# A change to a kernel

A Trainium2 kernel in raw Bass. Each change is traced through the code before it is run; then its result is given, and at the end why.

## The inputs

From the reference program:

~~~python
D_MODEL = 1024
BATCH = 1
SEQ = 512
DEPTH = 1
DEC_BATCH = 8
DEC_SEQ = 1
PAST_LEN = 512
PAGE_SIZE = 128
HEAD_DIM = 64
HEADS_PER_GROUP = 4
DIL_GROUPS = ((128, 1), (512, 4), (2048, 16))
N_ATT_GROUPS = len(DIL_GROUPS)
ATT_WIDTH = N_ATT_GROUPS * HEADS_PER_GROUP * HEAD_DIM
ATT_OUT = HEADS_PER_GROUP * HEAD_DIM
QBLOCK = 128
POOL_WINDOWS = (2, 4, 8, 16)
N_POOL_GROUPS = len(POOL_WINDOWS)
POOL_WIDTH = D_MODEL // 2
POOL_GROUP = POOL_WIDTH // N_POOL_GROUPS
POOL_BUF = max(POOL_WINDOWS) - 1
SSM_WIDTH = D_MODEL // 2
SSM_GROUP_CH = 16
SSM_GROUPS = SSM_WIDTH // SSM_GROUP_CH
SSM_STATE = 64
N_BRANCH = 3
IN_COLS = 3 * ATT_WIDTH + POOL_WIDTH + SSM_WIDTH + N_BRANCH * D_MODEL
SPLIT_POINTS = (ATT_WIDTH, 2 * ATT_WIDTH, 3 * ATT_WIDTH,
                3 * ATT_WIDTH + POOL_WIDTH, 3 * ATT_WIDTH + POOL_WIDTH + SSM_WIDTH)
D_FF = ((8 * D_MODEL + 3 * 256 - 1) // (3 * 256)) * 256
ALPHA = (2 * DEPTH) ** 0.25
BETA = (8 * DEPTH) ** -0.25
LN_EPS = 1e-5
~~~

The reference program's inputs, by name, type and shape:

~~~text
x_prompt: float32 [1, 512, 1024]
x_sample: float32 [8, 1, 1024]
cache_k_w128: float32 [1, 8, 128, 4, 64]
cache_v_w128: float32 [1, 8, 128, 4, 64]
cache_k_w512: float32 [1, 8, 512, 4, 64]
cache_v_w512: float32 [1, 8, 512, 4, 64]
cache_k_w2048: float32 [1, 8, 512, 4, 64]
cache_v_w2048: float32 [1, 8, 512, 4, 64]
state_pool: float32 [1, 8, 15, 512]
state_ssm_re: float32 [1, 8, 32, 64]
state_ssm_im: float32 [1, 8, 32, 64]
w_in: float32 [1, 1024, 6400]
pool_w: float32 [1, 4, 128, 128]
pool_scale: float32 [1, 512]
ssm_lambda_re: float32 [1, 32, 64]
ssm_lambda_im: float32 [1, 32, 64]
ssm_b_re: float32 [1, 32, 64, 16]
ssm_b_im: float32 [1, 32, 64, 16]
ssm_c_re: float32 [1, 32, 16, 64]
ssm_c_im: float32 [1, 32, 16, 64]
ssm_d: float32 [1, 512]
ssm_log_step: float32 [1, 32]
ssm_w_glu: float32 [1, 512, 512]
w_br_att: float32 [1, 256, 1024]
w_br_pool: float32 [1, 512, 1024]
w_br_ssm: float32 [1, 512, 1024]
w_out: float32 [1, 1024, 1024]
ln1_g: float32 [1, 1024]
ln1_b: float32 [1, 1024]
ffn_w_gate: float32 [1, 1024, 2816]
ffn_w_up: float32 [1, 1024, 2816]
ffn_w_down: float32 [1, 2816, 1024]
ln2_g: float32 [1, 1024]
ln2_b: float32 [1, 1024]
~~~

## The kernel

This version passes the check below. Parts that the changes do not touch are left out, as marked.

~~~python
import math
from contextlib import ExitStack
import numpy as np
import concourse.bass as bass
from concourse import mybir
F32 = mybir.dt.float32
F32R = mybir.dt.float32r
I32 = mybir.dt.int32
ALU = mybir.AluOpType
ACT = mybir.ActivationFunctionType
AX = mybir.AxisListType
P = 128
D = 1024
SEQ, DEC = 512, 8
T = SEQ + DEC
HALF = T // 2
KD = D // P
# ... lines 18 to 22 left out
DILATION = (1, 4, 16)
PAST = 512
BACK = 128
POOL_W = (2, 4, 8, 16)
# ... lines 27 to 32 left out
EPS = 1e-5
BIG = 1e30
ROUND = 1.5 * 2.0 ** 23
SLOPE = [[2.0 ** (-8.0 * (4 * g + h + 1) / 12) for h in range(HEADS)] for g in range(N_GROUPS)]
PAN_SSM, PAN_POOL, PAN_POOLG, PAN_POOLB, PAN_QKV = 0, 4, 8, 16, 24
PAN_GLU, PAN_SSMBR, PAN_ATTG, PAN_ATTB, PAN_OUT = 42, 46, 62, 70, 72
PAN_FF, PAN_DOWN, PAN_END = 80, 124, 156
OUT_ATTB, OUT_OUT = PAN_ATTB, PAN_ATTB + 8
READ_FF = (OUT_OUT + 4) // 2
DOWN_K = (6, 6, 5, 5)
RAW, RING = 2, 4
POOL_ADDS = (0, 1, 2)
STACK = {9: (0, [0]), 10: (0, [1]), 11: (0, [2]), 12: (0, [3]), 13: (1, [0]), 14: (1, [1]), 15: (1, [2]), 16: (1, [3]),
         17: (2, [0, 1]), 18: (2, [2, 3]), 19: (3, [0]), 20: (3, [1]), 21: (3, [2]), 22: (3, [3])}
SP_LAG = 6
LOOK = 3
def panel_blocks(p):
    if PAN_POOLB <= p < PAN_QKV or PAN_GLU <= p < PAN_SSMBR:
        return 4
    if PAN_SSMBR <= p < PAN_ATTG:
        return 8 if p % 2 == 0 else 4
    if p >= PAN_DOWN:
        return DOWN_K[(p - PAN_DOWN) % 4]
    return 8
def qkv_panel(p):
    n = p - PAN_QKV
# ... lines 59 to 68 stand in the diff
    45: [("gated", 0), ("gated", 1)], 53: ["decode_consts"],
}
ATT_STEPS = [(h, i) for h in range(HEADS) for i in reversed(range(NT))]
def keys_of(g, i):
    return [kt for kt in range(NT) if kt <= i and (g or kt >= i - 1)]
def quads_of(n):
    blocks = [(g, kt) for g in range(N_GROUPS) for kt in keys_of(g, ATT_STEPS[n][1])]
    return [blocks[m:m + 4] for m in range(0, len(blocks), 4)]
def inner_steps():
    out = {}
    slots = [(p, k) for p in range(PAN_QKV + 9, PAN_ATTB) for k in range(panel_blocks(p))]
    where = 0
    for hc in range(2):
        if hc:
            where = slots.index((PAN_GLU, 0))
        parts = [[("v_tokens", hc, i)] for i in range(NT)] + [[("k_tokens", hc, i)] for i in range(NT)]
        steps = range(8 * hc, 8 * hc + 8)
        for n in list(steps) + [None]:
            before = None if n == steps[0] else (steps[-1] if n is None else n - 1)
            lead = [] if before is None else [("normalise", before)]
            if n is not None:
                parts += [lead + [("scores", n, 0)], [("scores", n, 1)], [("scores", n, 2)], []]
                lead = [("exp", n)]
            if before is not None:
                m = len(quads_of(before))
                if n is None:
# ... lines 95 to 109 left out
    at = slots.index((PAN_DEC + 2, 0))
# ... lines 111 to 118 left out
def build(nc, ins, outs):
# ... lines 120 to 128 left out
    with ctx:
        ctx.enter_context(nc.allow_non_contiguous_dma(reason="per-feature vectors: one element per partition"))
        place = [((nc.sbuf_base + 31) // 32) * 32]
        def at(name, shape, dt, offset=None):
            size = 4 * int(np.prod(shape[1:]))
            where = place[0] if offset is None else offset
            if offset is None:
                place[0] += (size + 31) // 32 * 32
            return nc.alloc_sbuf_tensor_at(name, shape, dt, offset=where)
        def region(size):
            where = place[0]
            place[0] += (size + 31) // 32 * 32
# ... lines 141 to 147 left out
        r_z = region(4 * KD * T)
        z = at("z", [P, KD, T], F32, r_z)
# ... lines 150 to 154 left out
        rcnt = at("rcnt", [P, 4, 16], F32)
# ... lines 156 to 158 left out
        sc32 = at("sc32", [32, 3 * P], F32, r_dec + 1024)
        dist32 = at("dist32", [32, 3 * P], F32)
        small = at("small", [P, 64], F32)
        pt32 = at("pt32", [P, 3, 32], F32, r_dec + 2560)
        diag32 = at("diag32", [32, 3, 32], F32, r_dec + 2944)
        s32 = at("s32", [P, 3, 32], F32, r_dec + 3328)
        stage_dec = at("stage_dec", [32, 512], F32)
        ln1g, ln1b, ln2g, ln2b = (vecs[:, 8 * n:8 * n + 8] for n in range(4))
        pscale, dskip = vecs[:, 32:36], vecs[:, 36:40]
        dexp = at("dexp", [P, 3, 2, 3, 32], F32, r_dec + 3712)
        hfin = at("hfin", [P, 2, 36], F32)
        rotk = at("rotk", [P, 6, 2, 16], F32)
        oldsum = at("oldsum", [P, 4, DEC], F32)
        ein1 = at("ein1", [P, 2, 4, NC], F32)
        dec01 = at("dec01", [P, 4, NC], F32)
        r1, r2, r3 = region(36096), region(18432), region(16640)
        r_u, r_y, r4 = region(8320), region(8320), region(23840)
        assert place[0] <= nc.sbuf_usable_end, place[0]
        xtok = at("xtok", [P, NT, D], F32, r2)
        xstok = at("xstok", [DEC, D], F32, r3)
        bp = at("bp", [P, 2, 4, CH, 32], F32, r1)
        bt = [at(f"bt{n}", [P, 4, 2, P], F32, r1 + 8192 + 4096 * n) for n in range(2)]
        cp = [at(f"cp{m}", [P, CH + 1, 2, 4, 32], F32, (r1 + 16384, r3)[m]) for m in range(2)]
        kbd = [at(f"kbd{m}", [P, CH, P], F32, (r1 + 25600, r3 + 9216)[m]) for m in range(2)]
        bpc = tg[:, :, :].rearrange("p a b -> p (a b)")[:, 0:CH * P].rearrange("p (k n q c) -> p k n q c", k=CH, n=2, q=4)
# ... lines 184 to 190 stand in the diff
        poolw = at("poolw", [P, 4, P], F32, r3 + 13312)
        upool = at("upool", [P, 4, 16 + T], F32, r4)
        ein = [at("ein0", [P, 2, 4, NC], F32, r4 + 8704), ein1]
        dec0 = [at("dec00", [P, 4, NC], F32, r4 + 10752), dec01]
        vsb = at("vsb", [P, 4, 2 * 72], F32, r4 + 11776)
        wrot = at("wrot", [P, 2, 4, NC], F32, r4 + 14080)
        grot = at("grot", [P, 2, 4, NC], F32, r4 + 16128)
        hst = at("hst", [P, 2, 4, 73], F32, r4 + 18176)
        st_out = at("st_out", [36, 2, P], F32, r4 + 20512)
        bbar = at("bbar", [P, 2, 16, 16], F32, r_y)
        cc = at("cc", [P, 2, 16, 16], F32, r_y + 2048)
        h0 = at("h0", [P, 2, DEC, 16], F32, r_y + 4096)
        par = at("par", [P, 34, 16], F32, r_y + 5120)
        braw = at("braw", [P, 2, 16, 16], F32, r1 + 16384)
        craw = at("craw", [P, 2, 4, 2, E], F32, r1 + 18432)
        h0raw = at("h0raw", [P, 2, P], F32, r1 + 22528)
        lrow = at("lrow", [16, 3, P], F32, r1 + 23552)
        srow = at("srow", [16, 2], F32, r1 + 25088)
        u_ssm = at("u_ssm", [P, 4, T], F32, r_u)
        yp_hi = at("yp_hi", [P, 4, T], F32R, r2)
        yp_lo = at("yp_lo", [P, 4, T], F32R, r2 + 8320)
        ys_hi = at("ys_hi", [P, 4, T], F32R, r3)
        ys_lo = at("ys_lo", [P, 4, T], F32R, r3 + 8320)
        q_t = at("q_t", [P, 2, 3, T], F32, r1)
        k_t = at("k_t", [P, 2, 3, T], F32, r1 + 12480)
# ... lines 216 to 222 left out
        cbuf = [at(f"cbuf{n}", [P, DEC, 256], F32, b) for n, b in enumerate((r1, r1 + 8192, r1 + 16384, r4, r4 + 8192))]
# ... lines 224 to 250 left out
        def sem(name):
            if name not in sems:
                sems[name] = ctx.enter_context(nc.semaphore(name))
            return sems[name]
# ... lines 255 to 265 left out
        def panel_source(p):
            if p < PAN_POOL:
                return v_in[:, :, COL_SSM + P * p:COL_SSM + P * (p + 1)]
            if p < PAN_POOLG:
                c = COL_POOL + P * (p - PAN_POOL)
                return v_in[:, :, c:c + P]
            if p < PAN_POOLB:
                c = COL_GATE + D + P * (p - PAN_POOLG)
# ... lines 274 to 290 left out
        def _(sp):
            def load(p, slot, src, blocks, wait, rows_of=None):
# ... lines 293 to 295 left out
                sp.dma_start(dst, src).then_inc(raw_full[slot], 16)
            sent = {}
            def store(dst, src, name):
                sent[name] = sent.get(name, 0) + 16
                sp.dma_start(dst, src).then_inc(sem(name), 16)
# ... lines 301 to 307 left out
            for n, (b, c, h) in enumerate(((b_re, c_re, ssm_re), (b_im, c_im, ssm_im))):
# ... lines 309 to 312 left out
            for dst, src in loads:
                sp.dma_start(dst, src).then_inc(par_in, 16)
# ... lines 315 to 319 left out
            for n, vec in enumerate((ln1_g, ln1_b, ln2_g, ln2_b)):
                loads.append((vecs[:, 8 * n:8 * n + 8], vec[0].rearrange("(k p) -> p k", p=P)))
            for dst, src in loads:
                sp.dma_start(dst, src).then_inc(vec_in, 16)
# ... lines 324 to 336 left out
            def cache_load(n):
                g, cache = n % 3, (cache_k, cache_v)[n // 3]
                keys, step = (P, DILATION[g]) if g < 2 else (PAST // DILATION[2], DILATION[2])
                src = cache[g][0].rearrange("b (r s) h e -> r s b (h e)", s=step)[:, 0]
                sp.dma_start(cbuf[n][0:keys, :, :], src).then_inc(sem(f"cache_in{n}"), 16)
            for p in range(RAW, PAN_OUT):
                load(p, p % RAW, panel_source(p), panel_blocks(p), p - RAW + 1, 2 if p >= PAN_ATTB else None)
                for step in AFTER.get(p - SP_LAG, []) + [x for k in range(8) for x in INNER.get((p - SP_LAG, k), [])]:
                    if step[0] == "ssm_out":
                        ct = step[1]
                        sp.wait_ge(sem("state_staged"), ct + 1)
                        for n, (prompt, sample) in enumerate(((ssmre_p, ssmre_s), (ssmim_p, ssmim_s))):
# ... lines 349 to 352 left out
                    if step == "pool_old":
# ... lines 354 to 356 left out
                    if step[0] in ("v_tokens", "k_tokens"):
                        name, hc, i = step
# ... lines 359 to 388 left out
            for n, vec in enumerate((ln2_g, ln2_b)):
                sp.dma_start(gb[:, n, :], vec[0].unsqueeze(0).broadcast_to([P, D])).then_inc(sem("gb_in"), 16)
            with sp.Fori(0, KF) as i:
                for j, view in enumerate((v_gate, v_up)):
                    load(None, j, view[:, :, bass.ds(i * P, P)], 8, i * 2 + (PAN_FF + j - RAW + 1))
            with sp.Fori(0, KD) as i:
                k0 = 0
                for j, blocks in enumerate(DOWN_K):
# ... lines 397 to 410 left out
        def _(pool):
            count = [0]
            def link(ins):
                count[0] += 1
                ins.then_inc(sem("pool_seq"), 1)
                pool.wait_ge(sem("pool_seq"), count[0])
            def lo(slot, raw_slot, blocks, n):
                pool.wait_ge(hi_done, n + 1)
                nc.gpsimd.tensor_tensor(w_lo[:, slot, 0:blocks * P], raw[:, raw_slot, 0:blocks * P],
                                        w_hi[:, slot, 0:blocks * P].bitcast(F32), ALU.subtract).then_inc(lo_done, 1)
            nc.gpsimd.memset(ones[:, :], 1.0).then_inc(consts, 1)
            pool.wait_ge(consts, 1)
            nc.gpsimd.affine_select(out=ident[:, :], in_=ones[:, :], compare_op=ALU.is_equal, fill=0.0, base=0,
                                    pattern=[[-1, P]], channel_multiplier=1).then_inc(consts, 1)
            for p in range(2):
                lo(p % RING, p % RAW, panel_blocks(p), p)
            for g, w in enumerate(POOL_W):
                link(nc.gpsimd.affine_select(out=wsel[:, g, :], in_=ones[:, 0:DEC], compare_op=ALU.is_ge, fill=0.0,
                                             base=-(PBUF - w + 1), pattern=[[-PBUF, DEC]], channel_multiplier=1))
                link(nc.gpsimd.affine_select(out=wsel[:, g, :], in_=wsel[:, g, :], compare_op=ALU.is_ge, fill=0.0,
                                             base=PBUF - 1, pattern=[[PBUF, DEC]], channel_multiplier=-1))
            link(nc.gpsimd.iota(rcnt[:, 0, :], pattern=[[1, 16]], base=1, channel_multiplier=0,
                                allow_small_or_imprecise_dtypes=True))
            link(nc.gpsimd.iota(dist32[:, 0:128], pattern=[[-1, P]], base=P, channel_multiplier=0,
                                allow_small_or_imprecise_dtypes=True))
            link(nc.gpsimd.iota(dist32[:, 128:256], pattern=[[-4, P]], base=4 * P, channel_multiplier=0,
                                allow_small_or_imprecise_dtypes=True))
            nc.gpsimd.iota(dist32[:, 256:288], pattern=[[-16, 32]], base=512, channel_multiplier=0,
                           allow_small_or_imprecise_dtypes=True).then_inc(consts, 1)
            def bias_tables():
                pool.wait_ge(sem("state_turned"), 4)
                pool.wait_ge(sem("pool_split"), 4)
                link(nc.gpsimd.iota(tdi[:, :], pattern=[[-1, 512]], base=384, channel_multiplier=1))
                link(nc.gpsimd.iota(td[:, 1, :], pattern=[[-1, 512]], base=384, channel_multiplier=1,
                                    allow_small_or_imprecise_dtypes=True))
                link(nc.gpsimd.affine_select(out=td[:, 1, :], in_=td[:, 1, :], compare_op=ALU.is_ge, fill=BIG,
                                             base=384, pattern=[[-1, 512]], channel_multiplier=1))
# ... lines 448 to 458 stand in the diff
                pool.wait_ge(sem("x1_high"), c + 1)
                nc.gpsimd.tensor_tensor(x_lo[:, c, :], z[:, c, :], x_hi[:, c, :].bitcast(F32), ALU.subtract
                                        ).then_inc(sem("x1_split"), 1)
            lo(LOOK % RING, LOOK % RAW, 8, PAN_FF + LOOK)
            with pool.Fori(0, KF // 2 - 1) as i:
                for j in range(4):
                    lo((PAN_FF + j) % RING, j % RAW, 8, i * 4 + (PAN_FF + 4 + j))
            with pool.Fori(0, KD) as i:
                for j in range(4):
                    lo((PAN_DOWN + j) % RING, j % RAW, DOWN_K[j], i * 4 + (PAN_DOWN + j))
            for n, t in enumerate(POOL_ADDS):
                pool.wait_ge(sem("y_scaled"), t + 1)
                nc.gpsimd.tensor_tensor(ztok[:, t, :], ztok[:, t, :], gb[:, 1, :], ALU.add).then_inc(sem("y_added_pool"), 1)
        @block.tensor
        def _(pe):
            mm = nc.tensor.matmul
            def tr(out, in_):
                n = in_.partition_size()
                return nc.tensor.transpose(out, in_, ident[0:n, 0:n])
            def multiply(slot, blocks, hi, lo, out_pair, k0=0, first=True, last=True, inner=None,
                         ready=None, middle=None):
                for k in range(blocks):
                    if ready is not None:
                        pe.wait_ge(ready, k + 1)
                    wh, wl = (w[:, slot, P * k:P * k + P] for w in (w_hi, w_lo))
                    for m, (w, x) in enumerate(((wh, hi), (wh, lo), (wl, hi))):
# ... lines 485 to 487 left out
                    if inner is not None:
                        if k == blocks - 1:
                            ins.then_inc(panel_done, 1)
                        for step in INNER.get((inner, k), []):
                            run(step)
# ... lines 493 to 525 left out
            def ssm_prep(ct):
                m = ct % 2
                pe.wait_ge(sem("spread"), ct + 1)
                if ct == 0:
                    pe.wait_ge(sem("par_read"), 3)
                    pe.wait_ge(sem("psum_old_read"), 1)
# ... lines 532 to 546 left out
            def lag_kernels(ct):
# ... lines 548 to 554 left out
            def ssm_in(ct):
# ... lines 556 to 564 left out
            def ssm_out(ct):
# ... lines 566 to 592 left out
            def pool_old():
# ... lines 594 to 596 left out
                pe.wait_ge(drained[0], PAN_POOLG // 2)
                pe.wait_ge(drained[1], PAN_POOLG // 2)
# ... lines 599 to 602 left out
                for g in range(4):
                    ins = tr(ps[0:PBUF + DEC, 5, P * g:P * g + P], upool[:, g, 16 + SEQ - PBUF:16 + T])
                ins.then_inc(sem("pool_turned"), 1)
            def pool_mix():
                for g in range(4):
                    pe.wait_ge(sem("diff_done"), g + 1)
# ... lines 609 to 614 left out
                    for h in range(2):
                        ins = mm(ps[:, 4 + 2 * (g % 2) + h, 0:HALF], poolw[:, g, :],
                                 upool[:, g, 16 + HALF * h:16 + HALF * (h + 1)], start=True, stop=True)
                    ins.then_inc(sem("pool_mixed"), 1)
            def v_tokens(hc, i):
# ... lines 620 to 629 left out
            def k_tokens(hc, i):
                pe.wait_ge(sem("v_tokens"), NT * hc + i + 1)
# ... lines 632 to 699 left out
            def probs(n, m):
# ... lines 701 to 708 left out
                if m < len(quads):
                    for j, _ in enumerate(quads[m]):
# ... lines 711 to 713 left out
                if m >= 1:
                    if m == 1 and n >= 1:
                        pe.wait_ge(sem("o_split"), n)
                    for j, (g, kt) in enumerate(quads[m - 1]):
# ... lines 718 to 721 left out
            todo = {"turn_params": turn_params, "ssm_prep": ssm_prep, "ssm_in": ssm_in, "ssm_out": ssm_out,
                    "lag_kernels": lag_kernels,
                    "pool_old": pool_old, "pool_mix": pool_mix, "v_tokens": v_tokens, "k_tokens": k_tokens,
# ... lines 725 to 727 left out
            def run(step):
                name, args = (step[0], step[1:]) if isinstance(step, tuple) else (step, ())
                if name in todo:
                    todo[name](*args)
            for step in AFTER[-1]:
                run(step)
            pe.wait_ge(sem("x_split"), NT + 1)
            for p in range(PAN_ATTB):
# ... lines 736 to 747 left out
                for step in AFTER.get(p, []):
                    run(step)
            pe.wait_ge(sem("decode_done"), 1)
            for p in range(PAN_ATTB, PAN_OUT):
                pe.wait_ge(lo_done, p + 1)
                for o in range(4):
                    n = OUT_ATTB + 4 * (p - PAN_ATTB) + o
                    pe.wait_ge(drained[n % 2], n // 2)
                    for k in range(2):
                        wh, wl = (w[:, p % RING, 512 * k + P * o:512 * k + P * o + P] for w in (w_hi, w_lo))
                        for m, (w, x) in enumerate(((wh, ya_hi), (wh, ya_lo), (wl, ya_hi))):
# ... lines 759 to 795 left out
            def turn(o, read, free):
# ... lines 797 to 801 left out
            def down_turn(i, first):
                for o in range(2):
                    k0 = 0
                    for j, blocks in enumerate(DOWN_K):
# ... lines 806 to 812 left out
                        if j == 0 and o == 1:
                            turn(0, i * 1 + (READ_FF + KF // 2 + 1), i * 1 + (FF_READS + KF // 2))
                        if j == 0 and o == 0 and not first:
                            turn(1, i * 1 + (READ_FF + KF // 2), i * 1 + (FF_READS + KF // 2 - 1))
# ... lines 817 to 819 left out
            turn(1, READ_FF + KF // 2 + KD // 2, FF_READS + KF // 2 + KD // 2 - 1)
        @block.scalar
        def _(act):
            A = nc.scalar.activation
            def hi(slot, raw_slot, blocks, n, turn, used=None):
                act.wait_ge(raw_full[raw_slot], turn)
# ... lines 826 to 834 left out
            for i in range(NT):
                act.wait_ge(sem("x_turned"), i + 1)
                A(x_hi[:, :, P * i:P * i + P], ps[:, 2 * i:2 * i + 2, :].rearrange("p b (c t) -> p (b c) t", t=P), ACT.Copy
                  ).then_inc(sem("x_high"), 1)
            act.wait_ge(sem("x_turned"), NT + 1)
            A(x_hi[:, :, SEQ:T], ps[:, 0, 0:DEC * KD].rearrange("p (c b) -> p c b", b=DEC), ACT.Copy).then_inc(sem("x_high"), 1)
            for p in range(2):
                hi_static(p)
            hi_static(2)
            def params():
                act.wait_ge(sem("angle_done"), 1)
                A(par[:, 6, :], par[:, 4, :], ACT.Sin).then_inc(sem("sin_done"), 1)
                A(par[:, 7, :], par[:, 5, :], ACT.Sin).then_inc(sem("sin_done"), 1)
            def evacuate(p):
                if p >= PAN_ATTB or PAN_POOLB <= p < PAN_QKV:
                    return
                act.wait_ge(panel_done, p + 1)
                b = 2 * (p % 2)
                if p < PAN_POOL:
                    u = u_ssm[:, p, 0:SEQ].rearrange("p (s c) -> p c s", s=CH)
                    A(u[:, 0:32, :], ps[:, b, 0:256].rearrange("p (c s) -> p c s", s=CH), ACT.Copy)
                    A(u[:, 32, 0:4], ps[:, b, 256:260], ACT.Copy)
                    A(u[:, 32, 4:8], ps[:, b + 1, 0:4], ACT.Copy)
                    A(u[:, 33:64, :], ps[:, b + 1, 4:252].rearrange("p (c s) -> p c s", s=CH), ACT.Copy)
                    A(u_ssm[:, p, SEQ:T], ps[:, b + 1, 252:260], ACT.Copy).then_inc(drained[p % 2], 1)
# ... lines 860 to 865 stand in the diff
                        for hc in range(2):
                            act.wait_ge(sem(f"v_tokens_sent{hc}"), 16 * 9)
                            act.wait_ge(sem(f"k_tokens_sent{hc}"), 16 * 9)
                    A(rows(tga[:, p - PAN_ATTG, :]), pair(p % 2), ACT.Tanh, scale=0.5).then_inc(drained[p % 2], 1)
                elif p >= PAN_SSMBR:
                    if p % 2 == 0:
                        if p in (PAN_SSMBR, PAN_SSMBR + 2):
                            act.wait_ge(sem("glu_used"), 4)
                        else:
                            act.wait_ge(drained[1], (p - 3) // 2 + 1)
                        A(rows(tg[:, (p - PAN_SSMBR) // 2 % 2, :]), pair(0), ACT.Tanh, scale=0.5).then_inc(drained[0], 1)
                elif p < PAN_GLU:
                    kind, g, hc = qkv_panel(p)
                    if p == PAN_QKV:
                        act.wait_ge(sem("y_formed"), 4)
                    if kind == 2 and hc == 1 and g == 0:
                        act.wait_ge(sem("v_turned"), NT)
                        act.wait_ge(sem("decode_kept"), 3)
                    dst = (q_t[:, hc, g, :], k_t[:, hc, g, :], v_t[:, g, :])[kind]
                    A(rows(dst), pair(p % 2), ACT.Copy).then_inc(drained[p % 2], 1)
                else:
                    n = p - PAN_GLU
                    if n >= 2:
                        act.wait_ge(sem("glu_used"), n - 1)
                    A(rows(tg[:, n % 2, :]), pair(p % 2), ACT.Tanh, scale=0.5).then_inc(drained[p % 2], 1)
            def expand(ct):
# ... lines 892 to 903 left out
            def ssm_prep(ct):
# ... lines 905 to 910 left out
            def ssm_in(ct):
# ... lines 912 to 915 left out
            def ssm_out(ct):
# ... lines 917 to 935 left out
            def pool_old():
                act.wait_ge(sem("pool_turned"), 1)
                A(stage_dec[0:PBUF + DEC, :], ps[0:PBUF + DEC, 5, :], ACT.Copy).then_inc(sem("pool_staged"), 1)
            def pool_mix():
# ... lines 940 to 942 left out
            def v_tokens(hc, i):
                act.wait_ge(sem("v_turned"), NT * hc + i + 1)
                A(v_tok[:, i, :, P * hc:P * hc + P], ps[:, 4 + i, 0:384].rearrange("p (g c) -> p g c", g=3),
                  ACT.Copy).then_inc(sem("v_tokens"), 1)
# ... lines 947 to 958 left out
            def decode_softmax():
                act.wait_ge(sem("s32_done"), 1)
                A(sc32[:, 0:291], sc32[:, 0:291], ACT.Exp, bias=small[0:32, 1:2], scale=0.125,
                  accum_out=small[0:32, 2:3]).then_inc(sem("e32_done"), 1)
# ... lines 963 to 971 left out
            def exp(n):
                act.wait_ge(sem("max_done"), n + 1)
                cols = P * sum(len(quad) for quad in quads_of(n))
                A(sc[:, n % 2, 0:cols], sc[:, n % 2, 0:cols], ACT.Exp, bias=small[:, 8 + n % 2:9 + n % 2], scale=0.125,
                  accum_out=small[:, 10 + n % 2:11 + n % 2]).then_inc(sem("exp_done"), 1)
# ... lines 977 to 992 left out
            todo = {"expand": expand, "ssm_prep": ssm_prep, "ssm_in": ssm_in, "ssm_out": ssm_out,
                    "v_tokens": v_tokens, "k_tokens": k_tokens, "exp": exp, "probs": probs, "gelu": gelu, "params": params, "pool_old": pool_old, "pool_mix": pool_mix,
                    "gelu_split": gelu_split, "gated": gated, "decode_rep": decode_rep, "decode_softmax": lambda _: decode_softmax(),
                    "decode_out": lambda _: decode_out()}
            def run(step):
                name, args = (step[0], step[1:]) if isinstance(step, tuple) else (step, ())
                if name in todo:
                    todo[name](*args)
            for step in AFTER[-1]:
                run(step)
            for p in range(PAN_OUT):
                hi_static(p + LOOK)
                for k in range(panel_blocks(p)):
                    for step in INNER.get((p, k), []):
                        run(step)
# ... lines 1008 to 1012 left out
                for step in AFTER.get(p, []):
                    run(step)
# ... lines 1015 to 1028 left out
            A(lnr[:, L_STD, :], lnr[:, L_VAR, :], ACT.Sqrt, bias=small[:, 48:49]).then_inc(sem("std_done"), 1)
# ... lines 1030 to 1081 left out
            A(rn[:, 0, :], mv[:, :, 1], ACT.Sqrt, bias=small[:, 48:49]).then_inc(sem("std2_done"), 1)
# ... lines 1083 to 1087 left out
        def _(dve):
# ... lines 1089 to 1091 left out
            def link(ins):
                count[0] += 1
                ins.then_inc(sem("dve_seq"), 1)
                dve.wait_ge(sem("dve_seq"), count[0])
            def tell(ins, name):
                told[name] = told.get(name, 0) + 1
                ins.then_inc(sem(name), 1)
                dve.wait_ge(sem(name), told[name])
            def cmul(out_r, out_i, a, s_r, s_i, conj, u, w, part):
                tt = V.tensor_tensor
                tt(u, a, s_r, ALU.mult)
                link(tt(w, a, s_i, ALU.mult))
                tt(out_r, part(u, 0), part(w, 1), ALU.add if conj else ALU.subtract)
                link(tt(out_i, part(u, 1), part(w, 0), ALU.subtract if conj else ALU.add))
            for i in range(NT):
                dve.wait_ge(sem("x_high"), i + 1)
                tell(V.tensor_tensor(x_lo[:, :, P * i:P * i + P], ps[:, 2 * i:2 * i + 2, :].rearrange("p b (c t) -> p (b c) t", t=P),
                                     x_hi[:, :, P * i:P * i + P].bitcast(F32), ALU.subtract), "x_split")
            dve.wait_ge(sem("x_high"), NT + 1)
            tell(V.tensor_tensor(x_lo[:, :, SEQ:T], ps[:, 0, 0:DEC * KD].rearrange("p (c b) -> p c b", b=DEC),
                                 x_hi[:, :, SEQ:T].bitcast(F32), ALU.subtract), "x_split")
# ... lines 1113 to 1120 left out
            def turn_params():
# ... lines 1122 to 1124 left out
                for n in range(2):
                    src = ps[:, 5 + n, :].rearrange("p (a g h) -> p a g h", g=2, h=16)
                    for g in range(2):
                        r = slice(64 * g, 64 * g + 64)
                        ins = V.tensor_scalar(cc[r, n, :, :], src[r, :, g, :], (1.0, -1.0)[n], None, ALU.mult)
# ... lines 1130 to 1139 left out
            def params():
                def ts(out, a, s1, s2, o1, o2):
                    link(V.tensor_scalar(v(out), v(a), s1, s2, o1, o2))
                def tt(out, a, b, op):
                    link(V.tensor_tensor(v(out), v(a), v(b), op))
                def stt(out, a, s, b, o1, o2):
                    link(V.scalar_tensor_tensor(v(out), v(a), s, v(b), o1, o2))
                def exp(out, a):
# ... lines 1148 to 1150 left out
                    stt(TMP2, TMP, -0.693359375, a, ALU.mult, ALU.add)
                    stt(TMP2, TMP, 2.12194440e-4, TMP2, ALU.mult, ALU.add)
                    ts(TMP3, TMP2, 1 / 5040.0, None, ALU.mult, ALU.bypass)
                    for f in (720.0, 120.0, 24.0, 6.0, 2.0, 1.0):
                        stt(TMP3, TMP3, 1 / f, TMP2, ALU.add, ALU.mult)
                    link(V.tensor_scalar(v(KI).bitcast(I32), v(TMP), 127.0, 2.0 ** 23, ALU.add, ALU.mult))
                    stt(out, TMP3, 1.0, KI, ALU.add, ALU.mult)
                exp(ST, ST)
                tt(MAG, LR, ST, ALU.mult)
                exp(MAG, MAG)
                tt(TH, LI, ST, ALU.mult)
# ... lines 1162 to 1166 left out
                stt(RED, TMP, -c1, TH, ALU.mult, ALU.add)
                stt(RED, TMP, -c2, RED, ALU.mult, ALU.add)
                stt(RED, TMP, -c3, RED, ALU.mult, ALU.add)
# ... lines 1170 to 1172 left out
                tt(TMP, SHALF, SHALF, ALU.mult)
                ts(COS, TMP, -2.0, 1.0, ALU.mult, ALU.add)
                tt(LBR, MAG, COS, ALU.mult)
                tt(LBI, MAG, SIN, ALU.mult)
# ... lines 1177 to 1179 left out
                tt(TMP, LR, LR, ALU.mult)
                tt(TMP2, LI, LI, ALU.mult)
                tt(TMP, TMP, TMP2, ALU.add)
                link(V.reciprocal(v(TMP), v(TMP)))
                tt(CFR, CFR, TMP, ALU.mult)
                tt(CFI, CFI, TMP, ALU.mult)
                for a, b in ((LBR, L2R), (L2R, L4R), (L4R, L8R)):
                    cmul_par(b, a, a, False)
                for a, b in ((MAG, A8), (A8, A8), (A8, A8)):
                    tt(b, a, a, ALU.mult)
# ... lines 1190 to 1194 left out
                w1, w2 = (x[:, 0:512].rearrange("p (n a h) -> p n a h", n=2, a=16) for x in (t1, t2))
# ... lines 1196 to 1203 left out
            def unit_square():
                def tt(out, a, b, op):
                    link(V.tensor_tensor(v(out), v(a), v(b), op))
                both = par[:, PR:PR + 2, :]
                V.tensor_tensor(par[:, TMP:TMP + 2, :], both, both, ALU.mult)
                tt(TMP3, PR, PI, ALU.mult)
                V.tensor_tensor(v(PR), v(TMP), v(TMP2), ALU.subtract)
                link(V.tensor_scalar(v(PI), v(TMP3), 2.0, None, ALU.mult))
                link(V.tensor_tensor(par[:, TMP:TMP + 2, :], both, both, ALU.mult))
                tt(TMP, TMP, TMP2, ALU.add)
                link(V.tensor_scalar(v(TMP), v(TMP), -0.5, 1.5, ALU.mult, ALU.add))
                link(V.tensor_tensor(both, both, v(TMP).unsqueeze(1).broadcast_to([P, 2, 16]), ALU.mult))
            def powers(ct):
# ... lines 1217 to 1226 left out
                for a, conj, top in ((bpc, False, CH), (cpc, True, CH + 1)):
                    for k, name in ((1, LBR), (2, L2R), (4, L4R), (8, L8R)):
# ... lines 1229 to 1231 left out
                        w1, w2 = (x[:, 0:128 * c].rearrange("p (k q c) -> p k q c", q=4, c=16) for x in (t1, t2))
# ... lines 1233 to 1239 left out
                for k in range(6):
                    c = 1 << k
                    s_r, s_i = (rotk[:, k, n, aq].unsqueeze(1).unsqueeze(3).broadcast_to([P, 2, 4, c]) for n in range(2))
                    w1, w2 = (x[:, 0:8 * c].rearrange("p (n q c) -> p n q c", n=2, q=4) for x in (t1, t2))
# ... lines 1244 to 1247 left out
            def lag_kernels(ct):
# ... lines 1249 to 1257 left out
            def scan(ct):
# ... lines 1259 to 1262 left out
                w1, w2 = (x[:, 0:8 * NC].rearrange("p (n q c) -> p n q c", n=2, q=4) for x in (t1, t2))
# ... lines 1264 to 1273 left out
                for n in range(2):
                    L = (LBR, LBI)[n]
                    d = (t1, t2)[n][:, 0:64].rearrange("p (n b q) -> p n b q", n=2, q=4)
# ... lines 1277 to 1279 left out
                u, w = (x[:, 0:64].rearrange("p (n b q) -> p n q b", n=2, q=4) for x in (t1, t2))
                V.tensor_tensor(hst[:, 0, :, 65:73], u[:, 0], w[:, 1], ALU.subtract)
# ... lines 1282 to 1285 left out
            def ssm_out(ct):
# ... lines 1287 to 1295 left out
                tell(V.tensor_tensor(a, a, u, ALU.mult), "g_in")
                dve.wait_ge(sem("g_tanh"), ct + 1)
                tell(V.scalar_tensor_tensor(u, tw[:, 1, :], 1.0, u, ALU.add, ALU.mult), "gelu_done")
            def low_rows(dst, high, ct, scale, name):
                link(V.scalar_tensor_tensor(dst[:, ct, 0:SEQ].rearrange("p (c s) -> p c s", s=CH),
                                            u_ssm[:, ct, 0:SEQ].rearrange("p (s c) -> p c s", s=CH), scale,
                                            high[:, ct, 0:SEQ].bitcast(F32).rearrange("p (c s) -> p c s", s=CH),
                                            ALU.mult, ALU.subtract))
                tell(V.scalar_tensor_tensor(dst[:, ct, SEQ:T], u_ssm[:, ct, SEQ:T], scale,
                                            high[:, ct, SEQ:T].bitcast(F32), ALU.mult, ALU.subtract), name)
            def gated(ct):
                dve.wait_ge(sem("ys_high"), ct + 1)
                low_rows(ys_lo, ys_hi, ct, 0.25, "ys_split")
            def gelu_split():
                for ct in range(4):
                    dve.wait_ge(sem("gelu_high"), ct + 1)
                    low_rows(ys_lo, ys_hi, ct, 0.5, "gelu_split_done")
            def pool_old():
                dve.wait_ge(consts, 3)
                dve.wait_ge(vec_in, 16 * N_VEC)
                for g in (3, 2, 1, 0):
                    link(V.tensor_scalar(rcnt[:, g, :], rcnt[:, 0, :], float(POOL_W[g]), None, ALU.min))
                link(V.reciprocal(rcnt[:, :, :], rcnt[:, :, :]))
                dve.wait_ge(drained[(PAN_POOL + 2) % 2], (PAN_POOL + 2) // 2 + 1)
                dve.wait_ge(drained[(PAN_POOL + 3) % 2], (PAN_POOL + 3) // 2 + 1)
                link(V.memset(upool[:, :, 0:16], 0.0))
# ... lines 1322 to 1346 stand in the diff
                    tell(V.tensor_scalar(rows(tw[:, g % 2, :]), pair(2 + g % 2), pscale[:, g:g + 1], None, ALU.mult),
                         "pool_scaled")
                    dve.wait_ge(sem("pool_high"), g + 1)
                    tell(V.tensor_tensor(yp_lo[:, g, :], tw[:, g % 2, :], yp_hi[:, g, :].bitcast(F32), ALU.subtract), "pool_split")
            def v_tokens(hc, i):
                if i < NT - 1:
                    return
                dve.wait_ge(sem("v_turned"), NT * (hc + 1))
                for n, src in enumerate((q_t[:, hc, :, SEQ:T], k_t[:, hc, :, SEQ:T], v_t[:, :, SEQ:T])):
                    tell(V.tensor_copy(dexp[:, n, hc, :, :].rearrange("p g (b h) -> p g b h", h=4),
                                       src.unsqueeze(3).broadcast_to([P, 3, DEC, 4])), "decode_kept")
            def decode_consts():
                rep = ident[0:32, 0:32].rearrange("p (b h) -> p h b", h=4)
                link(V.tensor_reduce(small[0:32, 4:8], rep, AX.X, ALU.add))
                link(V.tensor_copy(hmask[:, :, :], small[0:32, 4:8].unsqueeze(2).broadcast_to([32, 4, E])))
                for g in range(N_GROUPS):
                    for h in range(HEADS):
                        link(V.memset(small[0:32, 32 + 4 * g + h:33 + 4 * g + h], -8.0 * SLOPE[g][h]))
                for g in range(N_GROUPS):
                    link(V.tensor_tensor(small[0:32, 12:16], small[0:32, 4:8], small[0:32, 32 + 4 * g:36 + 4 * g], ALU.mult))
                    link(V.tensor_reduce(small[0:32, 44 + g:45 + g], small[0:32, 12:16], AX.X, ALU.add))
            def decode_own(_):
                dve.wait_ge(sem("reps_done"), 3)
                for g in range(N_GROUPS):
                    w1 = tw[0:32, 0, 0:256]
                    link(V.tensor_tensor(w1, reps[0][:, g, :], reps[1][:, g, :], ALU.mult))
# ... lines 1373 to 1386 left out
            def decode_scores():
                dve.wait_ge(sem("s_turned"), 1)
                for g in range(N_GROUPS):
                    keys = P if g < 2 else 32
                    c = slice(P * g, P * g + keys)
                    link(V.scalar_tensor_tensor(sc32[:, c], dist32[:, c], small[0:32, 44 + g:45 + g], ps[0:32, 4, c],
                                                ALU.mult, ALU.add))
            def decode_softmax():
                link(V.reduce_max(small[0:32, 0:1], sc32[:, 0:291], AX.X))
                tell(V.tensor_scalar(small[0:32, 1:2], small[0:32, 0:1], -0.125, None, ALU.mult), "s32_done")
                dve.wait_ge(sem("e32_done"), 1)
                link(V.reciprocal(small[0:32, 3:4], small[0:32, 2:3]))
                tell(V.tensor_scalar(sc32[:, 0:291], sc32[:, 0:291], small[0:32, 3:4], None, ALU.mult), "p_done")
# ... lines 1400 to 1402 left out
            def decode_out():
                dve.wait_ge(sem("od_high"), 1)
                for h in range(2):
                    r = slice(64 * h, 64 * h + 64)
                    ins = V.tensor_tensor(ya_lo[r, :, SEQ:T], ps[r, 6:8, 0:16].rearrange("p c (b h) -> p c b h", h=2)[:, :, :, h],
                                          ya_hi[r, :, SEQ:T].bitcast(F32), ALU.subtract)
# ... lines 1409 to 1420 left out
            def scores(n, g):
# ... lines 1422 to 1430 left out
                if g == N_GROUPS - 1:
                    link(V.reduce_max(small[:, 12 + n % 2:13 + n % 2], sc[:, n % 2, 0:col + w], AX.X))
                    tell(V.tensor_scalar(small[:, 8 + n % 2:9 + n % 2], small[:, 12 + n % 2:13 + n % 2], -0.125, None,
                                         ALU.mult), "max_done")
            def normalise(n):
                cols = P * sum(len(quad) for quad in quads_of(n))
                dve.wait_ge(sem("exp_done"), n + 1)
                link(V.reciprocal(small[:, 14 + n % 2:15 + n % 2], small[:, 10 + n % 2:11 + n % 2]))
                tell(V.tensor_scalar(sc[:, n % 2, 0:cols], sc[:, n % 2, 0:cols], small[:, 14 + n % 2:15 + n % 2], None,
                                     ALU.mult), "p_normed")
            def probs(n, m):
# ... lines 1442 to 1446 left out
                tell(V.tensor_tensor(ya_lo[r, h // 2, P * i:P * i + P], ps[r, 6, 0:P],
                                     ya_hi[r, h // 2, P * i:P * i + P].bitcast(F32), ALU.subtract), "o_split")
# ... lines 1449 to 1461 left out
                    b, v = n % 2, OUT_ATTB + n
                    if n % 4 < 3:
                        dve.wait_ge(sem("att_out"), 3 * (p - PAN_ATTB) + n % 4 + 1)
                    else:
                        dve.wait_ge(panel_done, p + 1)
                    V.scalar_tensor_tensor(rows(tw[:, b, :]), rows(tga[:, n, :]), 1.0, pair(b), ALU.add, ALU.mult
                                           ).then_inc(drained[b], 1)
                    dve.wait_ge(drained[b], v // 2 + 1)
                    tell(V.tensor_tensor(z[:, n, :], z[:, n, :], tw[:, b, :], ALU.add), "m_summed")
                    if n > 0:
                        m_low(n - 1)
                    if n == KD - 1:
                        m_low(n)
            def m_low(n):
                dve.wait_ge(sem("m_high"), n + 1)
                V.scalar_tensor_tensor(m_lo[:, n, :], z[:, n, :], 0.5, m_hi[:, n, :].bitcast(F32), ALU.mult,
                                       ALU.subtract).then_inc(sem("m_split"), 1)
            def glu(p):
                n = p - PAN_GLU
                dve.wait_ge(drained[p % 2], p // 2 + 1)
                t = tg[:, n % 2, :]
                link(V.scalar_tensor_tensor(u_ssm[:, n, 0:SEQ].rearrange("p (s c) -> p c s", s=CH),
                                            t[:, 0:SEQ].rearrange("p (c s) -> p c s", s=CH), 1.0,
                                            u_ssm[:, n, 0:SEQ].rearrange("p (s c) -> p c s", s=CH), ALU.add, ALU.mult))
                tell(V.scalar_tensor_tensor(u_ssm[:, n, SEQ:T], t[:, SEQ:T], 1.0, u_ssm[:, n, SEQ:T], ALU.add, ALU.mult),
# ... lines 1487 to 1493 stand in the diff
            def run(step):
                name, args = (step[0], step[1:]) if isinstance(step, tuple) else (step, ())
                if name in todo:
                    todo[name](*args)
            for step in AFTER[-1]:
                run(step)
            for p in range(PAN_OUT):
                for k in range(panel_blocks(p)):
                    for step in INNER.get((p, k), []):
                        run(step)
                if PAN_POOLB <= p < PAN_QKV or (PAN_SSMBR <= p < PAN_ATTG and p % 2):
                    branch(p)
                if p >= PAN_ATTB:
                    att_branch(p)
                if PAN_GLU <= p < PAN_SSMBR:
                    glu(p)
                for step in AFTER.get(p, []):
                    run(step)
            stt = V.scalar_tensor_tensor
            acc, accq, shift = lnr[:, L_ACC, :], lnr[:, L_ACCQ, :], lnr[:, L_SHIFT, :]
            def add_square(c):
                dve.wait_ge(sem("squared"), c + 1)
                sq = lnr[:, L_SQ + c % 2, :]
                if c == 0:
                    tell(V.tensor_copy(accq, sq), "square_used")
                else:
                    tell(V.tensor_tensor(accq, accq, sq, ALU.add), "square_used")
            V.memset(small[:, 48:49], EPS)
            for c in range(KD):
                p, b = PAN_OUT + c, (OUT_OUT + c) % 2
                x_c = [x[:, c, :].bitcast(F32) for x in (x_hi, x_lo)]
                if c < 4:
# ... lines 1526 to 1529 left out
                    stt(rows(z[:, c, :]), rows(z[:, c, :]), ALPHA, pair(b), ALU.mult, ALU.add).then_inc(drained[b], 1)
# ... lines 1531 to 1535 left out
                    elif c == 3:
# ... lines 1537 to 1539 left out
                        for n in range(4):
                            tell(V.tensor_tensor(z[:, n, :], z[:, n, :], shift, ALU.subtract), "centred")
                        link(stt(acc, shift, -4.0, acc, ALU.mult, ALU.add))
                        for n in range(4):
                            add_square(n)
                else:
                    link(V.tensor_tensor(z[:, c, :], x_c[0], x_c[1], ALU.add))
                    link(stt(z[:, c, :], z[:, c, :], ALPHA, shift, ALU.mult, ALU.subtract))
# ... lines 1548 to 1558 left out
            stt(rows(var), pair(3), 1.0 / D, rows(off), ALU.mult, ALU.subtract).then_inc(drained[3], 1)
# ... lines 1560 to 1563 left out
            def scaled(c):
                stt(z[:, c, :], z[:, c, :], ln1g[:, c:c + 1], rstd, ALU.mult, ALU.mult).then_inc(sem("x1_scaled"), 1)
# ... lines 1566 to 1572 left out
            with dve.Fori(0, KF // 2) as i:
                for j in range(2):
# ... lines 1575 to 1582 left out
                    V.scalar_tensor_tensor(f_lo[:, c, :], tw[:, j:j + 1, :], 0.5, f_hi[:, c, :].bitcast(F32), ALU.mult,
                                           ALU.subtract).then_inc(sem("f_split"), 1)
# ... lines 1585 to 1629 left out
def kernel(**inputs):
# ... lines 1631 to 1639 left out
    for n, shape in enumerate(_OUTS):
# ... lines 1641 to 1644 left out
~~~

## The check

Each version is built for the chip and then run in the instruction-level simulator with its race detector on. The run must end, and the outputs must be finite and agree with the reference within bounds. A version can fail by a data race, a semaphore race, a deadlock, NaN or inf, wrong values, a read of memory that it has not written, or a refusal by the build. The simulator fills memory that was never written with NaN and refuses most reads of bytes that still belong to an earlier tile.

## Change 1, to the kernel above

~~~diff
--- before.py
+++ after.py
@@ -59,10 +59,10 @@
     return (n % 9) // 3, n % 3, n // 9
 AFTER = {
     -1: ["turn_params", "params", ("powers", 0)],
-    9: ["pool_old", ("expand", 0), ("powers", 1)], 10: [("ssm_prep", 0)],
-    11: [("lag_kernels", 0), ("ssm_in", 0), ("expand", 1), ("scan", 0)], 12: [("ssm_prep", 1)],
-    13: [("lag_kernels", 1), "pool_diff", ("ssm_in", 1), ("ssm_out", 0)], 14: ["pool_mix", ("powers", 2)],
-    15: [("expand", 2), ("scan", 1)], 16: [("ssm_prep", 2)], 17: [("lag_kernels", 2), ("powers", 3), ("ssm_in", 2)],
+    8: [("pool_diff", 0)], 9: [("pool_diff", 1), "pool_old", ("expand", 0), ("powers", 1)], 10: [("pool_diff", 2), ("ssm_prep", 0)],
+    11: [("pool_diff", 3), ("lag_kernels", 0), ("ssm_in", 0), ("expand", 1), ("scan", 0)], 12: [("ssm_prep", 1)],
+    13: [("lag_kernels", 1), ("ssm_in", 1), ("powers", 2), ("ssm_out", 0)], 14: ["pool_mix", ("expand", 2)],
+    15: [("scan", 1)], 16: [("ssm_prep", 2)], 17: [("lag_kernels", 2), ("powers", 3), ("ssm_in", 2)],
     18: [("ssm_out", 1), ("expand", 3)], 19: [("scan", 2)], 20: [("ssm_prep", 3)],
     21: [("lag_kernels", 3), ("ssm_in", 3), ("ssm_out", 2)], 22: [("scan", 3)],
     24: [("ssm_out", 3), ("gelu", 0)], 25: [("gelu", 1)], 26: [("gelu", 2)], 27: [("gelu", 3)], 28: ["gelu_split"], 29: ["bias"],
@@ -184,7 +184,7 @@
         cpc = at("cpc", [P, CH + 1, 2, 4, 16], F32, r_dec)
         t1 = at("t1", [P, 1024], F32, r1 + 29696)
         t2 = tw[:, :, :].rearrange("p a b -> p (a b)")
-        wide = [a[:, 0:SEQ + 16] for a in (t1, t2)]
+        wide = [at(f"wide{n}", [P, SEQ + 16], F32, r_z + 4 * (5 * T + n * (SEQ + 16))) for n in range(2)]
         spool = at("spool", [120, 512], F32, r1 + 33792)
         ust = [at(f"ust{ct}", [P, 4, 2, NC + DEC], F32, b) for ct, b in enumerate((r2, r1 + 33792, r4 + 21536))]
         ust.append(ust[1])
@@ -448,11 +448,31 @@
                 nc.gpsimd.affine_select(out=td[:, 0, :], in_=td[:, 1, :], compare_op=ALU.is_ge, fill=BIG,
                                         base=BACK - 384, pattern=[[1, 512]], channel_multiplier=-1
                                         ).then_inc(sem("td_base"), 1)
+            def pool_diff(g):
+                tt, stt = nc.gpsimd.tensor_tensor, nc.gpsimd.scalar_tensor_tensor
+                w = POOL_W[g]
+                if g == 0:
+                    pool.wait_ge(sem("pool_turned"), 1)
+                    pool.wait_ge(sem("psum_old_read"), 1)
+                n, size, cur, turn = 1, SEQ + 16, upool[:, g, 0:16 + SEQ], 0
+                while n < w:
+                    out = wide[turn]
+                    link(tt(out[:, 2 * n - 1:size], cur[:, 2 * n - 1:size], cur[:, n - 1:size - n], ALU.add))
+                    cur, turn, n = out, 1 - turn, 2 * n
+                tot = cur[:, 16:16 + SEQ]
+                new = upool[:, g, 16 + SEQ:16 + T]
+                tt(small[:, 16:32], tot[:, 0:16], rcnt[:, g, :], ALU.mult)
+                link(tt(oldsum[:, g, :], oldsum[:, g, :], new, ALU.add))
+                stt(new, oldsum[:, g, :], 1.0 / w, new, ALU.mult, ALU.subtract)
+                stt(upool[:, g, 32:16 + SEQ], tot[:, 16:SEQ], 1.0 / w, upool[:, g, 32:16 + SEQ], ALU.mult, ALU.subtract)
+                tt(upool[:, g, 16:32], small[:, 16:32], upool[:, g, 16:32], ALU.subtract).then_inc(sem("diff_done"), 1)
             for p in range(2, PAN_OUT):
                 lo(p % RING, p % RAW, panel_blocks(p), p)
                 for step in AFTER.get(p - 4, []):
                     if step == "bias":
                         bias_tables()
+                    if step[0] == "pool_diff":
+                        pool_diff(step[1])
             for p in range(PAN_OUT, PAN_FF + LOOK):
                 lo(p % RING, p % RAW, 8, p)
             for c in range(KD):
@@ -860,6 +880,8 @@
                 elif p < PAN_POOLG:
                     A(rows(upool[:, p - PAN_POOL, 16:16 + T]), pair(p % 2), ACT.Copy).then_inc(drained[p % 2], 1)
                 elif p < PAN_POOLB:
+                    if p == PAN_POOLG + 5:
+                        act.wait_ge(sem("diff_done"), 4)
                     A(rows(z[:, p - PAN_POOLG, :]), pair(p % 2), ACT.Tanh, scale=0.5).then_inc(drained[p % 2], 1)
                 elif p >= PAN_ATTG:
                     if p == PAN_ATTG:
@@ -1322,25 +1344,6 @@
                 dve.wait_ge(sem("psum_old"), 1)
                 tell(V.tensor_copy(oldsum[:, :, :], ps[:, 4, 0:32].rearrange("p (g b) -> p g b", g=4)), "psum_old_read")
                 tell(V.memset(ust[1][:, :, 1, NC:], 0.0), "stack_zeros")
-            def pool_diff():
-                dve.wait_ge(sem("pool_turned"), 1)
-                for g, w in enumerate(POOL_W):
-                    src = upool[:, g, 0:16 + SEQ]
-                    n, size = 1, SEQ + 16
-                    bufs = wide
-                    cur, turn = src, 0
-                    while n < w:
-                        out = bufs[turn]
-                        link(V.tensor_tensor(out[:, 2 * n - 1:size], cur[:, 2 * n - 1:size], cur[:, n - 1:size - n], ALU.add))
-                        cur, turn, n = out, 1 - turn, 2 * n
-                    tot = cur[:, 16:16 + SEQ]
-                    link(V.tensor_tensor(small[:, 16:32], tot[:, 0:16], rcnt[:, g, :], ALU.mult))
-                    link(V.tensor_tensor(oldsum[:, g, :], oldsum[:, g, :], upool[:, g, 16 + SEQ:16 + T], ALU.add))
-                    link(V.scalar_tensor_tensor(upool[:, g, 16 + SEQ:16 + T], oldsum[:, g, :], 1.0 / w,
-                                                upool[:, g, 16 + SEQ:16 + T], ALU.mult, ALU.subtract))
-                    link(V.scalar_tensor_tensor(upool[:, g, 32:16 + SEQ], tot[:, 16:SEQ], 1.0 / w,
-                                                upool[:, g, 32:16 + SEQ], ALU.mult, ALU.subtract))
-                    tell(V.tensor_tensor(upool[:, g, 16:32], small[:, 16:32], upool[:, g, 16:32], ALU.subtract), "diff_done")
             def pool_mix():
                 for g in range(4):
                     dve.wait_ge(sem("pool_mixed"), g + 1)
@@ -1487,7 +1490,7 @@
                      "glu_used")
             todo = {"turn_params": turn_params, "params": params, "powers": powers, "lag_kernels": lag_kernels, "scan": scan,
                     "ssm_out": ssm_out, "gelu": gelu, "gelu_split": gelu_split, "gated": gated, "pool_old": pool_old,
-                    "pool_diff": pool_diff, "pool_mix": pool_mix, "v_tokens": v_tokens, "decode_consts": decode_consts,
+                    "pool_mix": pool_mix, "v_tokens": v_tokens, "decode_consts": decode_consts,
                     "decode_own": decode_own, "decode_spread": decode_spread, "decode_scores": lambda _: decode_scores(),
                     "decode_softmax": lambda _: decode_softmax(), "decode_out": lambda _: decode_out(), "bias": bias,
                     "scores": scores, "normalise": normalise, "probs": probs}
~~~

### Trace

1. Hunks in order.
- AFTER: the string "pool_diff" at 13 becomes ("pool_diff", g) at 8, 9, 10, 11. ("powers", 2) moves from 14 to 13, before ("ssm_out", 0), and ("expand", 2) from 15 to 14.
- `wide`: was views of t1 and tw, now two [P, 528] tensors at r_z + 4*(5T + 528n).
- Pool: new `pool_diff(g)`, using upool, wide, small[:, 16:32], rcnt, oldsum, pool_seq and diff_done, dispatched after `lo(p)` from AFTER[p - 4].
- Scalar: `evacuate(13)` waits diff_done >= 4.
- Vector: `pool_diff` and its todo entry are removed.

2. Dispatch. `step == "bias"` stays. `step[0] == "pool_diff"` on a string compares one character, so strings fall through. On the other engines `run` looks the name up in todo; Vector's entry is gone, and the printed Scalar and tensor entries have none (lines 725 to 727 are left out). On sync the tuple matches no printed test. Each g runs once: after lo(12), lo(13), lo(14), lo(15).

3. Placement of wide. T = 520. wide0 covers z elements 2600 to 3127, wide1 3128 to 3655. z[:, 5] is 2600 to 3119, z[:, 6] runs to 3639, z[:, 7] starts at 3640. So the buffers touch chunks 5, 6 and 16 elements of 7, and end before 4160. Scalar writes z[:, 0..4] for panels 8..12, ending at 2599. For panel 13, `if p == PAN_POOLG + 5: act.wait_ge(sem("diff_done"), 4)` precedes the write of chunk 5, and panels 14 and 15 follow on the same queue. Whether another tensor aliases r_z in lines 150 to 154 is not printed. No other printed tensor uses that base.

4. Are all bytes of wide written before they are read? Take g = 3, w = 16. n=1 writes wide0[1:528] from upool[1:528] and [0:527]. n=2 writes wide1[3:528] from wide0[3:528] and [1:526]. n=4 writes wide0[7:528] from wide1[7:528] and [3:524]. n=8 writes wide1[15:528] from wide0[15:528] and [7:520]. `tot` begins at 16. Every read lies in the range written one pass before, and each pass is linked. For g = 0 there is one pass and tot is wide0[16:528]. No NaN enters here.

5. Inputs coming from other engines. upool[:, g, 16:] is written by Scalar for panels 4..7. The tensor engine waits both drained counts at PAN_POOLG // 2 = 4, which covers panels 0..7, then transposes and increments pool_turned on its last transpose. Pool waits that, so the Scalar writes and the transposes' reads both precede Pool's in-place writes. The 16 zeros, rcnt and oldsum come from Vector: links follow the minimums, the reciprocal and the memset, then `tell(V.tensor_copy(oldsum...), "psum_old_read")`. Pool waits psum_old_read >= 1. Both waits sit under g == 0, and later g follow on the same instruction stream, so they inherit them.

6. Missing links inside one g. `tt(small[:, 16:32], ...)` has no increment; the linked oldsum add comes next, and the last tt reads small. Does waiting for the add prove small landed? The Trainium skill's GPSIMD engine reference says each core begins the next instruction after its own share, and an instruction completes when all eight cores have drained writes. The later completion thus covers the earlier one. The passing Vector `cmul` rests on the same form. `new` reads oldsum after that link. The two stt and the final tt touch disjoint columns: 528:536, 32:528, 16:32. No input of one is an output of another, except small and oldsum, already covered.

7. diff_done is on the final tt only. By the same rule, its completion follows both stt instructions on every core, so tensor `pool_mix` at g + 1 and Scalar's wait at 4 see upool finished and the wide reads finished.

8. Between groups: g = 1's first pass writes wide0, which g = 0's stt read with no self-wait afterwards. lo(13) stands between and waits hi_done, which says nothing of that stt. This is write-after-read, and also a rewrite of small[:, 16:32]. All operands keep the same partitions, so each core touches only its own 16, in order; the stale-byte warning concerns partitions of another core. The hazard does not arise on that account. Whether the race detector wants a semaphore for a same-queue write-after-read is not stated; a residual doubt remains.

9. Operands. All tensors are SBUF and fp32, so the ban on GpSimd touching PSUM is respected: oldsum is the SBUF copy. `nc.gpsimd.scalar_tensor_tensor` is new on this engine; the Trainium skill does not say it is refused. In-place inputs align exactly with their outputs. Shapes: tot[:, 16:512] is 496 wide, as is upool 32:528; oldsum[:, g, :] is 8, as is new.

10. Deadlock. Pool blocks after lo(12) until tensor `pool_old` in AFTER[9]. Tensor needs lo through panel 9 for that, all issued. Vector `pool_old` waits panels 6 and 7 and psum_old. Panel 13 needs lo(13), behind pd0, which needs nothing of panel 10 or later. Scalar's wait at panel 13 needs pd3, behind lo(15), which needs hi(15). Scalar issues that at its iteration 12 (`hi_static(p + LOOK)`). At iteration 13 it first issues hi(16), whose raw slot 0 is freed by lo(14). Sync reaches load(16) after AFTER[9]'s `pool_old`, whose staging by Scalar is at iteration 9. No edge returns to panel 13's evacuation. pd0 to pd3 wait on nothing further, so the cycle is not there.

11. Moved powers(2). Vector order is now lag_kernels(1), powers(2), ssm_out(0), pool_mix. powers writes bpc (tg), cpc, t1 and t2; scan(0) at 11 is past. Its wait for expand(1), a Scalar step at 11, would be in the omitted lines 1217 to 1226. Nothing printed makes it need ssm_out(0). expand(2) on Scalar at 14 follows ssm_out(0) at 13, the same spacing as expand(3) after ssm_out(1) at 18, where cp[1] is reused. Its waits are left out (892 to 903). Tensor order among these steps is unchanged.

12. Removed Vector block. Its wait on pool_turned leaves with it. Later Vector pool_mix waits pool_mixed, which follows diff_done and so pool_turned. tw and t1 are no longer scratch for the sums, so powers(2) cannot collide with Pool. small[:, 16:32] is Pool's now; the printed Vector uses are columns 0:16 and 32:49. diff_done has one incrementing engine.

13. Weighing. The riskiest new access is wide inside z, closed by `act.wait_ge(sem("diff_done"), 4)` before chunk 5. The remaining doubts are the unlinked reuse of wide0 and small between groups, the new Pool instruction, and unseen waits around powers and expand. None leads to a shown fault, so the forecast is that the check passes.

Verdict before the run: it passes the check (chance of passing: 79 in 100).

### Result

The version was refused by the build.

~~~text
ValueError: I-674: Engine Pool is invalid for TensorScalarPtr instruction. Must be DVE. A scalar_tensor_tensor runs only on the Vector engine (DVE), and the compiler refuses the program. Use nc.vector.scalar_tensor_tensor
  line 1645, in kernel: build(nc, ins, outs)
  line 410, in build: @block.gpsimd
  line 475, in _: pool_diff(step[1])
  line 466, in pool_diff: stt(new, oldsum[:, g, :], 1.0 / w, new, ALU.mult, ALU.subtract)
~~~

## Trying a fix

The message refuses `stt(new, oldsum[:, g, :], 1.0 / w, new, ALU.mult, ALU.subtract)` in `pool_diff`: a `scalar_tensor_tensor` runs only on the Vector engine (DVE). The change set this off by moving the sums from Vector and taking `stt` from `nc.gpsimd`. The build stops at the first such call, so the second one, on `upool[:, g, 32:16 + SEQ]`, carries the same slip. A repair can scale and subtract with instructions that Pool already runs here, and leave the work on Pool. `tensor_tensor` is one. The factor is at hand: `rcnt` counts 1 to 16, is capped at `POOL_W[g]` and inverted, so its element 15 is 1/w in each group. `oldsum[:, g, :]` and the columns of `tot` from 16 can be scaled in place, with a link before each subtraction reads them.

~~~diff
--- before.py
+++ after.py
@@ -450,5 +450,5 @@
                                         ).then_inc(sem("td_base"), 1)
             def pool_diff(g):
-                tt, stt = nc.gpsimd.tensor_tensor, nc.gpsimd.scalar_tensor_tensor
+                tt = nc.gpsimd.tensor_tensor
                 w = POOL_W[g]
                 if g == 0:
@@ -464,6 +464,9 @@
                 tt(small[:, 16:32], tot[:, 0:16], rcnt[:, g, :], ALU.mult)
                 link(tt(oldsum[:, g, :], oldsum[:, g, :], new, ALU.add))
-                stt(new, oldsum[:, g, :], 1.0 / w, new, ALU.mult, ALU.subtract)
-                stt(upool[:, g, 32:16 + SEQ], tot[:, 16:SEQ], 1.0 / w, upool[:, g, 32:16 + SEQ], ALU.mult, ALU.subtract)
+                inv = rcnt[:, g, 15:16]
+                link(tt(oldsum[:, g, :], oldsum[:, g, :], inv.broadcast_to([P, DEC]), ALU.mult))
+                link(tt(tot[:, 16:SEQ], tot[:, 16:SEQ], inv.broadcast_to([P, SEQ - 16]), ALU.mult))
+                link(tt(new, oldsum[:, g, :], new, ALU.subtract))
+                link(tt(upool[:, g, 32:16 + SEQ], tot[:, 16:SEQ], upool[:, g, 32:16 + SEQ], ALU.subtract))
                 tt(upool[:, g, 16:32], small[:, 16:32], upool[:, g, 16:32], ALU.subtract).then_inc(sem("diff_done"), 1)
             for p in range(2, PAN_OUT):
~~~

Only `tensor_tensor` is left in `pool_diff`, so the refusal should go. The factors are powers of two, so the values should match the fused form. The four links use the `pool_seq` count and wait on nothing outside Pool; they also close the reads of `wide` before the next group writes it. What remains is the broadcast operand on Pool, and faults the refusal hid: an unseen tensor over `r_z`, or a wait around `powers` and `expand` in left-out lines. A pass is likelier than not. Chance of passing: 77 in 100.

The patched version passed the check.

The run confirms that the Vector-only instruction was the fault and that `tensor_tensor` with a broadcast of `rcnt[:, g, 15:16]` passes in its place; it was not run on a chip. The patch cures the fault for the check and keeps `pool_diff` on Pool. It gives up the fused form: two more instructions per group. The links on the two subtractions go beyond the refusal, and no run tested them alone.

## Why change 1 failed

The rule that decides the case comes from the message: a `scalar_tensor_tensor` runs only on the Vector engine. Shapes, memory and dtype play no part, since the operands are fp32 in SBUF. The removed Vector `pool_diff` made the same two calls through `V.scalar_tensor_tensor`, and that choice of engine protected them.

Scaling `tot` in place is harmless: `small[:, 16:32]` takes `tot[:, 0:16]`, and the scaled part starts at column 16.

On a chip. The build refuses this version, so no program exists and nothing reaches a chip.

The trace in hindsight. Step 9 went wrong. It says "`nc.gpsimd.scalar_tensor_tensor` is new on this engine" and takes the lack of a known refusal as permission. It checked memory and shapes, but not whether the engine supports the instruction; step 13 still lists "the new Pool instruction" among the doubts, yet forecasts a pass. The printed code gave a warning: before the change, the printed `scalar_tensor_tensor` calls go through `V`, while the printed compute calls on gpsimd are `tensor_tensor`, `iota`, `affine_select` and `memset`. That is a hint; the rule itself had to be known.

Step 11 is also false in a detail. It calls `("expand", 2)` at 14 after `("ssm_out", 0)` at 13 "the same spacing" as `("expand", 3)` after `("ssm_out", 1)`, but the latter two stand in the same list, at 18.

Step 8 left a doubt about reusing `wide0` and `small` between groups. In the patched version the linked subtraction closes the reads of `wide`. The last read of `small` has no wait of its own, but linked passes of the next group come after it and before `small` is written again. Whether the checker would have objected without the added links was not run.

To carry over. When a block moves from the Vector engine to gpsimd, check each instruction kind against what that engine accepts, before timing and semaphores. A `scalar_tensor_tensor` must stay on Vector or be split into simpler instructions that gpsimd accepts, such as `tensor_tensor` with a broadcast factor.
